# A change to a kernel

A Trainium2 kernel in raw Bass. Each change is traced through the code before it is run; then its result is given, and at the end why.

## The inputs

From the reference program:

~~~python
D_MODEL = 1024
BATCH = 1
SEQ = 512
DEPTH = 1
HEAD_DIM = 64
NSA_HEADS = 8
NSA_KV_GROUPS = 2
FOX_HEADS = 8
ROT_DIM = HEAD_DIM // 4
ROPE_THETA = 500000.0
CMP_BLOCK = 32
CMP_STRIDE = 16
SEL_BLOCK = 64
N_SEL = 8
WINDOW = 512
Q_BLOCK = 128
N_EXPERTS = 32
TOP_K = 4
D_FF = D_MODEL
SWIGLU_ALPHA = 1.702
SWIGLU_LIMIT = 7.0
MOE_BLOCK = 128
NORM_EPS = 1e-6
NEG = -1e30
FORCE_BONUS = 1e4
NSA_Q = NSA_HEADS * HEAD_DIM
NSA_KV = NSA_KV_GROUPS * HEAD_DIM
NSA_GATE = NSA_HEADS * 3
FOX_W = FOX_HEADS * HEAD_DIM
IN_SIZES = [NSA_Q, NSA_KV, NSA_KV, NSA_KV, NSA_KV, NSA_KV, NSA_KV, NSA_GATE, FOX_W, FOX_W, FOX_W, FOX_HEADS, D_MODEL, D_MODEL]
IN_COLS = sum(IN_SIZES)
IN_SPLITS = [int(v) for v in np.cumsum(IN_SIZES)[:-1]]
kernel_name = 'hybrid_nsa_fox_moe_block'
_drawn_inputs = setup_inputs
def setup_inputs(seed: int = 0) -> dict:
    key = jax.random.key(seed)
    ks = jax.random.split(key, 20)
    L, D, E, F = DEPTH, D_MODEL, N_EXPERTS, D_FF
    nrm = lambda k, shape: jax.random.normal(k, shape, jnp.float32)
    return {
        'x': nrm(ks[0], (BATCH, SEQ, D)),
        'positions': jax.random.randint(ks[1], (BATCH, 1), 0, 1024, jnp.int32) + jnp.arange(SEQ, dtype=jnp.int32)[None, :],
        'norm1_g': 1.0 + 0.02 * nrm(ks[2], (L, D)),
        'w_in': nrm(ks[3], (L, D, IN_COLS)) * D ** -0.5,
        'cmp_pos_emb': 0.1 * nrm(ks[4], (L, 2, CMP_BLOCK, HEAD_DIM)),
        'cmp_w1': nrm(ks[5], (L, 2, CMP_BLOCK * HEAD_DIM, HEAD_DIM)) * (CMP_BLOCK * HEAD_DIM) ** -0.5,
        'cmp_w2': nrm(ks[6], (L, 2, HEAD_DIM, HEAD_DIM)) * HEAD_DIM ** -0.5,
        'fox_f_bias': 2.0 + 0.5 * nrm(ks[7], (L, FOX_HEADS)),
        'w_proj_nsa': nrm(ks[8], (L, NSA_Q, D)) * NSA_Q ** -0.5,
        'w_proj_fox': nrm(ks[9], (L, FOX_W, D)) * FOX_W ** -0.5,
        'w_out': nrm(ks[10], (L, D, D)) * D ** -0.5,
        'norm2_g': 1.0 + 0.02 * nrm(ks[11], (L, D)),
        'router_w': nrm(ks[12], (L, D, E)) * D ** -0.5,
        'router_b': 0.01 * nrm(ks[13], (L, E)),
        'expert_w1': nrm(ks[14], (L, E, D, 2 * F)) * D ** -0.5,
        'expert_b1': 0.01 * nrm(ks[15], (L, E, 2 * F)),
        'expert_w2': nrm(ks[16], (L, E, F, D)) * F ** -0.5,
        'expert_b2': 0.01 * nrm(ks[17], (L, E, D)),
        'norm_f_g': 1.0 + 0.02 * nrm(ks[18], (D,)),
    }
def setup_inputs(seed=0):
    import zlib
    import numpy as np
    out = dict(_drawn_inputs(seed))
    spreads = {}
    factors = {'expert_b1': 8.0, 'expert_b2': 8.0, 'norm_f_g': 2.908}
    for name, (base, spread) in spreads.items():
        noise = np.random.default_rng([zlib.crc32(name.encode()), seed]).standard_normal(out[name].shape)
        drawn = base * np.exp(spread * noise) if base else spread * noise
        out[name] = __import__('jax').numpy.asarray(drawn.astype(out[name].dtype))
    for name, factor in factors.items():
        out[name] = (out[name] * factor).astype(out[name].dtype)
    return out
~~~

## The kernel

This version passes the check below. Parts that the changes do not touch are left out, as marked.

~~~python
from contextlib import ExitStack
import numpy as np
import concourse.bass as bass
from concourse import mybir
F32 = mybir.dt.float32
BF16 = mybir.dt.bfloat16
F16 = mybir.dt.float16
I32 = mybir.dt.int32
ALU = mybir.AluOpType
ACT = mybir.ActivationFunctionType
AX = mybir.AxisListType
P = 128
S = 512
D = 1024
NT = S // P
NK = D // P
DH = 64
NH = 8
G = 2
HPG = NH // G
CB, CS = 32, 16
NC = (S - CB) // CS + 1
ROT = DH // 4
E = 32
TOPK = 4
F = D
TG = 32
NG = 3
CAP = NG * TG
# ... lines 30 to 35 left out
EARLY, FIRST = NT - 1, 2 * TG
HOT_PARTS = {EARLY - 1: ((0, 4), (4, E)), EARLY: ((0, 4), (4, 16), (16, E))}
# ... lines 38 to 45 left out
N_VW = P + NH * 3 + NH
NCP = 32
P_OFF = {3: 0, 2: 512, 0: 896, 1: 1024}
P_LEN = 1280
# ... lines 50 to 60 left out
    def link(self, ins):
        ins.then_inc(self.sem, 1)
        self.n += 1
        self.eng.wait_ge(self.sem, self.turn + self.n)
    def enter(self, i, per):
        self.turn, self.first, self.per = i * per, self.n, per
# ... lines 67 to 81 left out
        self.bank = dict(names)
        self.at = {}
# ... lines 84 to 104 left out
def hybrid_block(nc, x, positions, norm1_g, w_in, cmp_pos_emb, cmp_w1, cmp_w2, fox_f_bias, w_proj_nsa,
                 w_proj_fox, w_out, norm2_g, router_w, router_b, expert_w1, expert_b1, expert_w2,
                 expert_b2, norm_f_g, rope_freqs, out):
    with ExitStack() as ctx:
        def sb(name, shape, dt=F32):
            return ctx.enter_context(nc.sbuf_tensor(name, shape, dt))
        def sem(name):
            return ctx.enter_context(nc.semaphore(name))
# ... lines 113 to 117 left out
        ring = sb("ring", [P, 12, 2048])
# ... lines 119 to 135 left out
        w_fox = staged(0, 3, NK, P)
        xs = sb("xs", [P, NT, D])
# ... lines 138 to 143 stand in the diff
        oT_nsa = sb("oT_nsa", [P, PAIRS, S])
        oT_fox = sb("oT_fox", [P, PAIRS, S])
        kT_sel_all = sb("kT_sel", [P, G, S])
        kT_win_all = sb("kT_win", [P, G, S])
# ... lines 148 to 154 left out
        def decay_of(h, t):
            w = P * (t + 1)
            if h == 0:
                return decay_hi[:, P_OFF[t]:P_OFF[t] + w]
            return decay_hi[:, P_LEN:P_LEN + w] if t == 1 else decay_lo[:, P_OFF[t]:P_OFF[t] + w]
# ... lines 160 to 175 stand in the diff
        v_cmp = sb("v_cmp", [G * NCP, P])
        gates = sb("gates", [P, NH * 3, NT])
        g1 = sb("g1", [P, NK])
        f_bias = sb("f_bias", [P, NH])
# ... lines 180 to 191 left out
        ps = ctx.enter_context(nc.psum_tensor("ps", [P, 8, 512], F32))
# ... lines 193 to 201 left out
        small_loaded = sem("small_loaded")
        pos_loaded = sem("pos_loaded")
        w_kv_loaded = sem("w_kv_loaded")
        w_small_loaded = sem("w_small_loaded")
        w_cmp_loaded = sem("w_cmp_loaded")
# ... lines 207 to 221 left out
        x_normed = sem("x_normed")
# ... lines 223 to 249 left out
        pT_hi_ready = sem("pT_hi_ready")
        decay_of_ready = sem("decay_of_ready")
# ... lines 252 to 259 stand in the diff
        qk_f = qk[:, :, :].rearrange("p a s -> p (a s)")
        gate_sig = [qk[:, 2 * b:2 * b + 2, :] for b in range(2)]
        b_rows = pT_f[:, 0:UP_B + DOWN_B]
# ... lines 263 to 269 stand in the diff
        w_r = v_sel[:, :, :].rearrange("p a b -> p (a b)")[:, 0:NK * E].rearrange("p (c e) -> p c e", c=NK)
        rt = [kk[:, g, :].rearrange("p (a t e) -> p a t e", a=4, t=NT) for kk in (kT_sel_all, kT_win_all) for g in range(G)]
# ... lines 272 to 274 left out
        value = v_sel[:, :, :].rearrange("p a b -> p (a b)")[:, NK * E:2 * NK * E].bitcast(F16).rearrange(
# ... lines 276 to 280 left out
        earlier, ones = (v_win[:, n, :].bitcast(F16)[:, 0:P] for n in range(2))
# ... lines 282 to 285 left out
        ss2, rs2, tmp3, tmp4, n_over, r_sum = (small2[:, 96 + 4 * n:100 + 4 * n] for n in range(6))
# ... lines 287 to 292 left out
        now_x, now_half, now_quarter = ([idx[:, 3 * E + 2 * n + b:3 * E + 2 * n + b + 1] for b in range(2)] for n in range(3))
        half_of, quarter_of = v_win[:, 3, 108:109], v_win[:, 3, 109:110]
        extra = v_fox[0:1, 3, :].bitcast(I32)
# ... lines 296 to 302 stand in the diff
            return [v[:, 1024 * n:1024 * n + 1024] for n in range(v.shape[1] // 1024)]
        oTn_f = oT_nsa[:, :, :].rearrange("p a s -> p (a s)")
# ... lines 305 to 310 left out
        yb = [v[:, 0:768] for v in halves(hT_f[:, 2048:4096])]
# ... lines 312 to 315 left out
        idx_q = pc_f[:, 0:NG * E].bitcast(I32).rearrange("p (e g) -> p e g", g=NG)
# ... lines 317 to 322 left out
        HC, HC_FIRST, FIRST_X, SLOTS_AT, SECOND_X = 0, 3, 2, 6, 7
# ... lines 324 to 332 left out
        def table_of(e, end):
            return ps[0:CAP, 0 if end <= HOT_PARTS[EARLY][0][1] else 1, 4 * e:4 * end].rearrange("p (e v) -> p e v", v=4)
# ... lines 335 to 337 left out
        def bias_of(e, first, n):
            col = b_cols[:, first:first + n].rearrange("p (k e) -> p k e", e=E)
            return col[:, :, e:e + 1] if isinstance(e, int) else col[:, :, bass.ds(e, 1)]
        now_b = cmp_one[:, :, :, :].rearrange("p a b c -> p (a b c)")
        up_now, down_now = (now_b[:, 32 * n:32 * n + w // TG].unsqueeze(2) for n, w in enumerate((UP_B, DOWN_B)))
# ... lines 343 to 361 stand in the diff
        router_loaded = sem("router_loaded")
        mix_full = sem("mix_full")
        mix_sig = sem("mix_sig")
        mix_free = sem("mix_free")
        mix_used = sem("mix_used")
        out_full = sem("out_full")
# ... lines 368 to 377 left out
        x2_stored = sem("x2_stored")
        pos_full = sem("pos_full")
        hot_ready = sem("hot_ready")
        table_full = sem("table_full")
        rows_ready = sem("rows_ready")
        parts_taken = sem("parts_taken")
        bias_turned = sem("bias_turned")
# ... lines 385 to 389 left out
        table_stored, last_table_stored = sem("table_stored"), sem("last_table_stored")
        idx_ready = sem("idx_ready")
        slabs_loaded = [sem("slabs_loaded%d" % b) for b in range(6)]
# ... lines 393 to 398 stand in the diff
        count_taken = sem("count_taken")
        spread_full = sem("spread_full")
# ... lines 401 to 416 left out
        ov_pe = sem("ov_pe")
        ov_dve = sem("ov_dve")
        ov_act = sem("ov_act")
        ov_y = sem("ov_y")
# ... lines 421 to 430 left out
        def _(sp):
# ... lines 432 to 505 left out
            def load_mix(c, b):
                w, s = w_mix[b], w_mix_loaded[b]
                for a in range(G):
                    src = w_proj_nsa[0].rearrange("(a i d) n -> a d i n", a=G, d=DH)[a]
                    sp.dma_start(w["pn"][a * DH:(a + 1) * DH, :, :], src[:, :, bass.ds(P * c, P)]).then_inc(s, 16)
                src = w_proj_fox[0].rearrange("(k p) n -> p k n", p=P)
                sp.dma_start(w["pf"][:, :, :], src[:, :, bass.ds(P * c, P)]).then_inc(s, 16)
# ... lines 513 to 515 left out
            for q in range(4):
                rows = b_rows[TG * q:TG * q + TG, :]
                sp.dma_start(rows[:, 0:UP_B].rearrange("e (n m) -> e n m", n=2),
                             expert_b1[0].rearrange("e (n j m) -> j e n m", n=2, j=4)[q]).then_inc(b_loaded, 16)
                sp.dma_start(rows[:, UP_B:UP_B + 512], expert_b2[0][:, q % 2 * 512:q % 2 * 512 + 512]).then_inc(b_loaded, 16)
                sp.dma_start(rows[:, UP_B + 512:], expert_b2[0][:, 256 * q:256 * q + 256]).then_inc(b_loaded, 16)
# ... lines 522 to 526 left out
            sp.dma_start(g2, norm2_g[0].rearrange("(c p) -> p c", p=P), allow_slow_non_contiguous=True)\
# ... lines 528 to 547 stand in the diff
                sp.dma_start(x2_d[1 + t * P:1 + (t + 1) * P, :], xs[:, t, :]).then_inc(x2_stored, 16)
# ... lines 549 to 584 stand in the diff
                    load_pair(e, u)
            def load_w2(e):
                for u in range(2):
                    sp.wait_ge(w2_used, 4 * (e - 1) + 2 * u + 2)
                    load_pair(e, NK // 2 + u)
            def load_last_w2():
                for s in range(NK // 2):
# ... lines 592 to 603 stand in the diff
            with sp.Fori(0, MAX_EXTRA) as o:
                with sp.If(total > o):
                    e = sp.value_load(extra[0:1, bass.ds(o, 1)], min_val=0, max_val=E - 1)
                    sp.wait_ge(w2_used, 4 * E - 2)
                    sp.wait_ge(ov_act, 2 * o + 2)
                    sp.sem_inc(sp_took, 1)
                    for c in range(NK):
                        src = expert_w1[0].rearrange("e (p c) n -> e p c n", p=P)[bass.ds(e, 1), :, c, :]
                        sp.dma_start(ring[:, c, :], src.rearrange("e p n -> (e p) n")).then_inc(ov_w, 16)
                    for c in range(4):
                        src = expert_w2[0].rearrange("e (p s k) n -> e p s (k n)", p=P, k=2)[bass.ds(e, 1), :, c, :]
                        sp.dma_start(ring[:, NK + c, :], src.rearrange("e p n -> (e p) n")).then_inc(ov_w, 16)
                    sp.wait_ge(ov_y, 32 * o + 32)
                    sp.sem_inc(sp_took, 1)
            for b in range(2):
                sp.wait_ge(y_stored[b], 32 * E // 2)
            for t in range(NT):
                sp.dma_start(y_in[t][:, 0, :], x2_d[1 + t * P:1 + (t + 1) * P, :]).then_inc(rows_loaded[t], 16)
# ... lines 622 to 626 left out
        def _(pool):
# ... lines 628 to 699 left out
            for j in range(1, PAIRS):
# ... lines 701 to 707 stand in the diff
                step.link(pool.memset(quarter_at[TG * q:TG * q + TG, :], float(4 * S + q)))
# ... lines 709 to 729 left out
            for t in range(EARLY):
                rooted_power(t)
            def first_gather(n, end, rows):
                pool.indirect_dma_start(out=xg[0][0:end, :], out_offset=None, in_=table_d[0:rows, :],
# ... lines 734 to 740 stand in the diff
            pool.wait_ge(last_table_stored, 16)
# ... lines 742 to 746 left out
            def gathered(b):
                for g in range(NG):
                    pool.indirect_dma_start(out=xg_rows[b][:, 256 * g:256 * g + 256], out_offset=None, in_=table_quarter,
                                            in_offset=bass.IndirectOffsetOnAxis(ap=now_q[b][:, g:g + 1], axis=0),
                                            bounds_check=4 * S - 1, oob_is_err=False).then_inc(xg_loaded[b], 16)
# ... lines 752 to 755 left out
            def scattered(b, count, halves=True):
                if halves:
                    scattered_halves(b)
                pool.indirect_dma_start(out=x2_quarter, out_offset=bass.IndirectOffsetOnAxis(ap=now_quarter[b], axis=0),
                                        in_=yb[b][:, 512:768], in_offset=None, bounds_check=4 * (S + 1) - 1, oob_is_err=False,
                                        compute_op=ALU.add).then_inc(y_stored[b], 16)
                pool.wait_ge(y_stored[b], 32 * count)
            def scattered_halves(b):
                pool.indirect_dma_start(out=x2_half, out_offset=bass.IndirectOffsetOnAxis(ap=now_half[b], axis=0),
                                        in_=yb[b][:, 0:512], in_offset=None, bounds_check=2 * (S + 1) - 1, oob_is_err=False,
                                        compute_op=ALU.add).then_inc(y_stored[b], 16)
            pool.wait_ge(idx_ready, 3)
# ... lines 768 to 770 left out
            def block(e, b, more, count):
# ... lines 772 to 780 left out
                if not (isinstance(count, int) and count == 0):
                    take(y_ready, e)
                    now_scatter(e - 1, o)
# ... lines 784 to 791 stand in the diff
            block(E - 3, 1, True, E // 2 - 1)
# ... lines 793 to 805 left out
            pool.sem_inc(ov_over, 1)
            with pool.Fori(0, MAX_EXTRA) as o:
                with pool.If(total > o):
                    for b in range(2):
# ... lines 810 to 822 stand in the diff
        def _(act):
            def evacuated(fills, name, ops):
                b, n = fills(name)
                act.wait_ge(work_full[b], n + 1)
                for out_ap, at, *scale in ops:
                    src = at(work(b))
# ... lines 829 to 831 left out
            for t in range(NT):
                act.wait_ge(rows_loaded[t], 16)
                act.activation(xn[:, t, :], xs[:, t, :], ACT.Square, accum_out=ss1[:, t:t + 1]).then_inc(squares, 1)
            act.wait_ge(third_root, 1)
            act.activation(xn[:, 2, :], xs[:, 2, :], ACT.Copy, scale=rs1[:, 2:3]).then_inc(third_normed, 1)
            pre = PreFills()
            act.wait_ge(small_loaded, 16)
            for c in range(0, NK, 2):
                b, n = pre("hT%d" % c)
                act.wait_ge(work_full[b], n + 1)
                act.activation(hT[:, c, :], work(b), ACT.Copy, scale=g1[:, c:c + 1]).then_inc(work_free[b], 1)
# ... lines 843 to 878 left out
            def take_gates(c):
                take_gate(pre, c, 0, "gn%d" % c)
                take_gate(pre, c, 1, "gf%d" % c)
# ... lines 882 to 947 left out
            def fox(j, last):
# ... lines 949 to 957 left out
                else:
                    take_q(f, "fk", k_fox, 1.0)
                    act.sem_inc(fox_qk_ready, 1)
# ... lines 961 to 963 left out
            for c in range(NK):
                act.wait_ge(mix_used, c + 1)
                act.activation(gate_sig[c % 2], gate_raw[:, c, :, :], ACT.Sigmoid).then_inc(mix_sig, 1)
            act.wait_ge(mix_used, NK + 2)
            for u in range(2 * NT):
# ... lines 969 to 971 left out
                act.activation(junk, xs[:, t, half], ACT.Square, accum_out=ss_half[:, u:u + 1]).then_inc(squares, 1)
                act.wait_ge(x2T_full, u + 1)
                m = 4 if u < 2 * NT - 1 else 2
                act.activation(x2T[u % 2][:, 0:m, :], turned_x2(u, 0, m).rearrange("p (c m) -> p c m", c=m), ACT.Copy)\
# ... lines 976 to 985 stand in the diff
                act.wait_ge(gt_ready, e + 1)
                act.activation(sg_b, gt_b, ACT.Sigmoid, scale=ALPHA).then_inc(sg_ready, 1)
            def take_y(e, b, k):
# ... lines 989 to 995 stand in the diff
                ins.then_inc(y_ready, 1)
# ... lines 997 to 1007 left out
            for n, (cols, signal) in enumerate(((slice(0, 512), y_half_ready), (slice(512, 768), y_ready))):
                act.wait_ge(w2_used, 4 * E - 3 + n)
                act.activation(yb[1][:, cols], y_last[:, cols], ACT.Copy, scale=gate_y[:, n, E - 1:E]).then_inc(signal, 1)
            act.wait_ge(extra_ready, 1)
            total = act.value_load(extra[0:1, NX:NX + 1], min_val=0, max_val=MAX_EXTRA)
            act.sem_inc(ov_act, 2)
# ... lines 1014 to 1038 left out
        def _(pe):
# ... lines 1040 to 1359 left out
            def turn_first_x(n=0):
                first, end = ((0, FIRST), (FIRST, CAP))[n]
                w, to = end - first, (ps[:, FIRST_X, :], ps[:, SECOND_X, 256:512])[n]
                every = xg[0][first:end, :].rearrange("a (m c) -> a c m", c=NK)
                pe.wait_ge(xg_loaded[0], 16 * n + 16)
                for c in range(NK):
                    ins = pe.transpose(to[:, c * w:(c + 1) * w], every[:, c, :], ident[first:end, first:end])
                ins.then_inc(xT_full, 1)
            for u in range(2 * NT):
                t, n = u // 2, u % 2
# ... lines 1370 to 1376 stand in the diff
                    if u == 2 * NT - 1 and k == 0:
                        fill_table(EARLY - 1, 0)
# ... lines 1379 to 1386 left out
                    if u == 2 * EARLY and k == 6:
                        count_earlier(EARLY - 1)
                    if u == 2 * NT - 1 and k == 6:
# ... lines 1390 to 1411 stand in the diff
                for q in range(4):
                    at = c % 2 * D + (q % 2) * 512
                    ins = pe.matmul(ps[TG * q:TG * q + TG, bank, :], gT[b][:, q // 2, c, :], rows[:, at:at + 512],
                                    start=(c == 0 and bank == Y_BANK), stop=(c == NK - 1), tile_position=(0, TG * q),
# ... lines 1416 to 1450 left out
            def expert(e, b):
# ... lines 1452 to 1455 left out
                def used(c, ins):
                    ins.then_inc(w1_used, 1)
# ... lines 1458 to 1464 stand in the diff
                    if c == 0:
                        turn_x2(2 * NT - 1)
                    if c == 1:
                        route(2 * NT - 1)
                    if c == 3:
# ... lines 1470 to 1495 stand in the diff
                pe.wait_ge(b_last_ready, 2)
                for n, w in enumerate((512, 256)):
                    pe.matmul(ps[:, Y_LAST + n, 0:w], ident[:, :], b_last[n], start=True, stop=False, skip_group_check=True)
# ... lines 1499 to 1511 left out
            with pe.Fori(0, MAX_EXTRA) as o:
                with pe.If(total > o):
# ... lines 1514 to 1518 left out
                    ins.then_inc(ov_pe, 1)
                    pe.wait_ge(ov_now, 6 * o + 2)
                    spread_rows(4, 4, 2, ov_row[0:CAP, 0:2]).then_inc(ov_pe, 1)
                    pe.wait_ge(ov_xg, 16 * o + 16)
                    *_, ins = turned_x(0)
# ... lines 1524 to 1530 stand in the diff
        @block.vector
        def _(dve):
            step = Steps(dve, dve_step)
            def take(semaphore, value):
                dve.wait_ge(semaphore, value)
                dve.sem_inc(dve_took, 1)
# ... lines 1537 to 1744 left out
            def spread_up(e, at):
                dve.tensor_copy(up_now, bias_of(e, 0, UP_B)).then_inc(up_taken, 1)
                dve.wait_ge(up_taken, at + 1)
                dve.transpose(blocks(b_up), up_now.broadcast_to([P, UP_B // TG, TG])).then_inc(b_up_ready, 1)
            def spread_down(e, at):
                dve.tensor_copy(down_now, bias_of(e, UP_B, DOWN_B)).then_inc(down_taken, 1)
                dve.wait_ge(down_taken, at + 1)
                dve.transpose(blocks(b_down), down_now.broadcast_to([P, DOWN_B // TG, TG])).then_inc(b_down_ready, 1)
            def turn_bias(c):
                if c == 2:
                    dve.wait_ge(b_loaded, 16 * 12)
                    dve.transpose(blocks(b_cols), blocks(b_rows)).then_inc(bias_turned, 1)
                elif c == 4:
                    dve.wait_ge(bias_turned, 1)
                    spread_up(0, 0)
            for c in range(NK):
                b = c % 2
                take(mix_sig, c + 1)
# ... lines 1763 to 1769 stand in the diff
            dve.wait_ge(consts2, 4)
            def add_x(u):
                t, n = u // 2, u % 2
                dve.wait_ge(out_full, u + 1)
                sl = xs[:, t, n * 512:(n + 1) * 512]
                dve.tensor_tensor(sl, sl, ps[:, u, :], ALU.add).then_inc(x2_ready, 1)
# ... lines 1776 to 1781 left out
            def refined(t):
# ... lines 1783 to 1786 left out
                dve.tensor_tensor(rs2[:, one], tmp3[:, one], tmp4[:, one], ALU.mult).then_inc(rs2_ready, 1)
# ... lines 1788 to 1829 left out
            def mark(t, part):
                first, end = HOT_PARTS[t][part] if t in HOT_PARTS else (0, E)
                wide = [P, end - first, CAP]
                dve.tensor_tensor(one_hot[:, first:end, :], slot_no.unsqueeze(1).broadcast_to(wide),
                                  placed_at[:, t, first:end].unsqueeze(2).broadcast_to(wide), ALU.is_equal).then_inc(hot_ready, 1)
            def take_first(n):
                some = slice(*((0, FIRST), (FIRST, CAP))[n])
                dve.wait_ge(table_full, (EARLY, EARLY + 2)[n])
                dve.tensor_scalar(idx_x[some, n:n + 1], table_of(0, 1)[some, :, 0], -1.0, float(S), ALU.mult, ALU.add).then_inc(idx_ready, 1)
            def take_first_x(n):
                groups = slice(*((0, FIRST // TG), (FIRST // TG, NG))[n])
                wide = [P, NK, groups.stop - groups.start, TG]
                src = (ps[:, FIRST_X, :], ps[:, SECOND_X, 256:512])[n]
                dve.wait_ge(xT_full, n + 1)
# ... lines 1844 to 1852 stand in the diff
                yield dve.scalar_tensor_tensor(to, to, 1.0 / PIECE, parts[0], ALU.mult, ALU.add)
# ... lines 1854 to 1866 stand in the diff
                for n, ins in enumerate(joined(row_of[:, 1, :], [split[:, :, v] for v in range(1, 4)])):
                    if n:
                        ins.then_inc(rows_ready, 1)
                    else:
                        step.link(ins)
            add_x(0)
            add_x(1)
            for t in range(NT):
# ... lines 1875 to 1887 left out
                if t:
                    dve.wait_ge(table_full, HOT_FIRST[t])
# ... lines 1890 to 1892 left out
                if t == EARLY - 1:
# ... lines 1894 to 1897 left out
                    mark(t, 1)
# ... lines 1899 to 1909 stand in the diff
                dve.tensor_scalar(to_quarter, quarters_, 4.0, quarter_of, ALU.mult, ALU.add).then_inc(signal, 1)
            def after_first():
                dve.wait_ge(table_full, NT + 5)
                at = [ps[:, SLOTS_AT, E * n:E * (n + 1)] for n in range(4)]
                slot_rows(idx_half, idx_quarter, at[0], at[2], idx_ready)
                for n in range(2):
                    dve.tensor_copy(gate_y[:, n, :], at[2 * n + 1]).then_inc(idx_ready, 1)
# ... lines 1917 to 1940 left out
            def take_x(e, b, landed):
                dve.wait_ge(xg_loaded[b], landed)
                dve.transpose(xT[b], by_chunk(xg_rows[b])).then_inc(xg_taken, 1)
                dve.wait_ge(xg_taken, e)
                dve.tensor_tensor(xT[b], xT[b], g2k.unsqueeze(1).unsqueeze(3).broadcast_to([P, NG, NK, TG]), ALU.mult)\
                   .then_inc(xT_ready, 1)
# ... lines 1947 to 1954 left out
            def expert(e, b, landed):
# ... lines 1956 to 1965 left out
                dve.sem_inc(hc_free, 1)
# ... lines 1967 to 1979 left out
            def spread_last():
                dve.tensor_copy(now_b[:, 64:64 + DOWN_B // TG].unsqueeze(2), bias_of(E - 1, UP_B, DOWN_B)).then_inc(down_taken, 1)
                dve.wait_ge(down_taken, E - 1)
                for n, blocks_ in enumerate((slice(0, 16), slice(16, 24))):
                    dve.transpose(blocks(b_last[n]), now_b[:, 64 + blocks_.start:64 + blocks_.stop].unsqueeze(2).broadcast_to(
# ... lines 1985 to 1994 stand in the diff
            with dve.Fori(0, E // 2 - 1) as i:
                for b, e, landed in ((1, 2 * i + 1, gather * i + gather + 32), (0, 2 * i + 2, gather * i + 2 * gather)):
# ... lines 1997 to 2004 left out
            with dve.Fori(0, MAX_EXTRA) as o:
                with dve.If(total > o):
# ... lines 2007 to 2012 left out
                    dve.tensor_scalar(ov_at, placed_at[:, :, bass.ds(e, 1)].rearrange("p t a -> p (t a)"),
                                      ov_s[:, bass.ds(o, 1)], None, ALU.subtract).then_inc(ov_part, 1)
# ... lines 2015 to 2101 left out
~~~

## The check

Each version is built for the chip and then run in the instruction-level simulator with its race detector on. The run must end, and the outputs must be finite and agree with the reference within bounds. A version can fail by a data race, a semaphore race, a deadlock, NaN or inf, wrong values, a read of memory that it has not written, or a refusal by the build. The simulator fills memory that was never written with NaN and refuses most reads of bytes that still belong to an earlier tile. The race detector takes semaphore waits and drains, with what follows from them, as order. Queue order serves between TensorE's matmuls and transposes, except in the row-tile case below; on another engine it does not order a compute instruction's write after an earlier compute instruction's read, whatever the distance. It also counts as data races, when nothing orders them, two engines on one PSUM bank and 32-partition quadrant, reads included; two matmuls from different row tiles of one tiling mode into one bank and quadrant; and two Pool instructions in which different Q7 cores both read or both write the same 16 partitions, the cores being counted from each operand's start partition. A wait on an engine's compute instruction covers its earlier compute instructions. Most reads of SBUF or PSUM bytes last written under another tensor's name are refused, padding included.

## Change 1, to the kernel above

~~~diff
--- before.py
+++ after.py
@@ -138,6 +138,7 @@
         hT = sb("hT", [P, NK, S])
         mixT = sb("mixT", [P, NK, S])
         mix_f = mixT[:, :, :].rearrange("p a b -> p (a b)")
+        mix_t = mix_f.rearrange("p (t k m) -> p t k m", t=NT, k=NK)
         probs = mix_f[:, 0:2 * P_LEN].rearrange("p (a b) -> p a b", a=2)
         ropeT = mix_f[:, 2 * P_LEN:2 * P_LEN + S]
         xn = mix_f.rearrange("p (t d) -> p t d", t=NT)
@@ -160,16 +161,16 @@
         def causal(h, t):
             return mask[:, S - P * (t + 1):S]
         v_fox = sb("v_fox", [P, NT, P])
-        pT = sb("pT", [P, 2, P_LEN])
-        pT_f = pT[:, :, :].rearrange("p a b -> p (a b)")
+        rope_pT = sb("rope_pT", [P, 2 * S + 2 * P_LEN])
+        rope_cos, rope_sin = (rope_pT[:, S * n:S * n + S] for n in range(2))
+        pT_f = rope_pT[:, 2 * S:]
+        pT = pT_f.rearrange("p (a b) -> p a b", a=2)
         kv_c = pT_f[:, 0:4 * S].rearrange("p (k g s) -> p k g s", k=2, g=G)
         pcT = sb("pcT", [P, S])
         pc = sb("pc", [P, NT, 2, NCP])
         mask = sb("mask", [P, S])
         cmp_neg = sb("cmp_neg", [P, NT, 2, NCP])
         cmp_one = sb("cmp_one", [P, NT, 2, NCP])
-        rope_cos = sb("rope_cos", [P, S])
-        rope_sin = sb("rope_sin", [P, S])
         ident = sb("ident", [P, P])
         swap = sb("swap", [P, P])
         kT_cmp = sb("kT_cmp", [P, G * NCP])
@@ -252,8 +253,8 @@
         o_free = sem("o_free")
         fox_qk_ready = sem("fox_qk_ready")
         fox_v_ready = sem("fox_v_ready")
-        table_d = nc.dram_tensor("table", (S + 1, D), F32, kind="Internal").ap()
-        x2_d = nc.dram_tensor("x2", (S + 1 + CAP, D), F32, kind="Internal").ap()
+        table_d = nc.dram_tensor("table", (S, D), F32, kind="Internal").ap()
+        x2_d = nc.dram_tensor("x2", (S + 1, D), F32, kind="Internal").ap()
         w_mix = [{"pn": staged(1024 * b, PAIRS, P), "pf": staged(1024 * b + 512, PAIRS, P)} for b in range(2)]
         w_o = [stage[:, 4096 + D * k:4096 + D * (k + 1)] for k in range(NK)]
         hT_f = hT[:, :, :].rearrange("p a s -> p (a s)")
@@ -263,7 +264,7 @@
         b_cols = pT_f[:, UP_B + DOWN_B:2 * (UP_B + DOWN_B)]
         b_down = pT_f[:, 0:DOWN_B]
         b_last = [pT_f[:, DOWN_B:DOWN_B + 512], pcT[:, 0:256]]
-        xn2 = hT_f.rearrange("p (t d) -> p t d", t=NT)
+        xn2 = hT_f[:, 0:2 * D].rearrange("p (t d) -> p t d", t=2)
         x2T = [oT_fox[:, b, :].rearrange("p (c m) -> p c m", c=4) for b in range(2)]
         junk = oT_nsa[:, 3, :]
         one_hot = qk_f[:, 0:E * CAP // 2].bitcast(F16).rearrange("p (e s) -> p e s", e=E)
@@ -296,7 +297,6 @@
         row_of, row_pad = v_fox[0:CAP, 0, 0:2 * E].rearrange("p (v e) -> p v e", v=2), v_fox[0:CAP, 0, 2 * E:3 * E]
         gate_y = v_fox[:, 1, 0:2 * E].rearrange("p (n e) -> p n e", n=2)
         split = v_fox[0:CAP, 2, :].rearrange("p (e v) -> p e v", v=4)
-        zero_sb = hT_f[0:CAP, 3 * D:4 * D]
         ov = [mix_f[:, 1024 * n:1024 * n + NX * E].rearrange("p (o e) -> p o e", o=NX) for n in range(2)]
         ov_o, ov_e, ov_s = (cmp_neg[:, :, :, :].rearrange("p a b c -> p (a b c)")[:, NX * n:NX * n + NX] for n in range(3))
         def halves(v):
@@ -343,19 +343,20 @@
         def blocks(v):
             return v.rearrange("p (k m) -> p k m", m=TG)
         xs_f = xs[:, :, :].rearrange("p t d -> p (t d)")
-        RESIDUAL = 6
-        W1_FIRST, W1_SECOND, W1_LATER = (0, 1, 2, 3), (4, 5, 2, RESIDUAL), (4, 5, 2, 3)
+        W1_FIRST, W1_LATER = (0, 1, 2, 3), (4, 5, 2, 3)
         W2_SLOTS, W2_LAST = (0, 1), W1_LATER[0:2]
         def pair_slot(k):
-            return xs_f if k == RESIDUAL else ring[:, 2 * k:2 * k + 2, :].rearrange("p c n -> p (c n)")
-        def w1_slots(e):
-            return {0: W1_FIRST, 1: W1_SECOND}.get(e, W1_LATER) if isinstance(e, int) else W1_LATER
+            return ring[:, 2 * k:2 * k + 2, :].rearrange("p c n -> p (c n)")
         def slab(k, h):
             return pair_slot(k)[:, 2048 * h:2048 * h + 2048]
         def last_load(s):
             return (last_loaded if s % 2 else slabs_loaded)[s // 2], 16
-        def up_slab(k, h, j):
-            return slab(k, h).rearrange("p (n j m) -> p n j m", n=2, j=4)[:, :, j, :]
+        def slabs_of(slots):
+            return [slab(k, h) for k in slots for h in range(2)]
+        def up_slab(rows, j):
+            return rows.rearrange("p (n j m) -> p n j m", n=2, j=4)[:, :, j, :]
+        FIRST_SLABS = slabs_of(W1_FIRST[0:2]) + [hT_f[:, 2 * D:4 * D], rope_pT[:, 0:2 * D], mix_f[:, 0:2 * D], xs_f[:, 0:2 * D]]
+        LONE = 4
         w_mix_loaded = [sem("w_mix_loaded%d" % b) for b in range(2)]
         w_o_loaded = sem("w_o_loaded")
         b_loaded = sem("b_loaded")
@@ -393,6 +394,7 @@
         w1_used = sem("w1_used")
         w2_used = sem("w2_used")
         now_ready = sem("now_ready")
+        lone_loaded = [(w_kv_loaded, 16), (w_small_loaded, 32), (w_cmp_loaded, 96), (small_loaded, 16)]
         xg_loaded = [sem("xg_loaded%d" % b) for b in range(2)]
         xT_full = sem("xT_full")
         xg_taken = sem("xg_taken")
@@ -528,20 +530,21 @@
               .then_inc(router_loaded, 16)
             sp.dma_start(g2k, norm2_g[0].rearrange("(p c) -> p c", p=P)).then_inc(router_loaded, 16)
             sp.dma_start(r_bias, router_b[0:1, :].partition_broadcast(P)).then_inc(router_loaded, 16)
-            sp.dma_start(table_d[S:S + 1, :], zero_sb[0:1, :]).then_inc(table_stored, 16)
-            sp.dma_start(x2_d[S + 1:, :], zero_sb).then_inc(x2_stored, 16)
             def load_pair(e, u):
                 if u < NK // 2:
                     src = expert_w1[0].rearrange("e (p u c) n -> e p u (c n)", p=P, c=2)
                 else:
                     src = expert_w2[0].rearrange("e (p u c) n -> e p u (c n)", p=P, c=4)
                 at = u % (NK // 2)
-                slot = w1_slots(e)[u] if u < NK // 2 else W2_SLOTS[at]
+                slot = (W1_FIRST if isinstance(e, int) and e == 0 else W1_LATER)[u] if u < NK // 2 else W2_SLOTS[at]
                 src = src[bass.ds(e, 1), :, at, :] if not isinstance(e, int) else src[e:e + 1, :, at, :]
                 sp.dma_start(pair_slot(slot), src.rearrange("e p n -> (e p) n")).then_inc(slabs_loaded[u], 16)
+            def load_lone(c):
+                src = expert_w1[0].rearrange("e (p c) n -> e p c n", p=P)[0, :, c, :]
+                sp.dma_start(FIRST_SLABS[c], src).then_inc(lone_loaded[c - LONE][0], 16)
             def store_table(t):
                 sp.wait_ge(x_normed, NT + t)
-                sp.dma_start(table_d[t * P:(t + 1) * P, :], xn2[:, t, :]).then_inc(
+                sp.dma_start(table_d[t * P:(t + 1) * P, :], xn2[:, t % 2, :]).then_inc(
                     table_stored if t < EARLY else last_table_stored, 16)
             def store_x2(t):
                 sp.wait_ge(x2_ready, 2 * t + 2)
@@ -549,36 +552,30 @@
             b, n = Fills(N_FOX_LAST, FOX_LAST)("gf")
             sp.wait_ge(work_full[b], n + 1)
             load_pair(0, 0)
+            load_lone(4)
+            sp.wait_ge(bias_turned, 1)
+            load_lone(5)
             sp.wait_ge(mix_sig, NK)
-            for u in range(1, 3):
-                load_pair(0, u)
+            load_pair(0, 1)
+            load_pair(1, 2)
             sp.wait_ge(mix_full, NK)
-            load_pair(0, 3)
-            for t in range(NT - 1):
+            load_pair(1, 3)
+            for t in range(EARLY):
                 store_x2(t)
                 store_table(t)
+                if t == 1:
+                    sp.wait_ge(out_full, 4)
+                    load_lone(6)
+                    sp.wait_ge(x2_stored, 16 * 2)
+                    load_lone(7)
             sp.wait_ge(out_full, 2 * NT)
-            for u in range(2):
-                sp.wait_ge(slabs_loaded[u], 16)
             load_pair(1, 0)
-            store_table(NT - 1)
-            store_x2(NT - 1)
+            store_table(EARLY)
+            store_x2(EARLY)
             load_pair(1, 1)
-            sp.wait_ge(x2_stored, 16 * (NT + 1))
-            sp.wait_ge(slabs_loaded[3], 16)
-            sp.wait_ge(xg_loaded[0], 32)
-            load_pair(1, 3)
             for u in range(2):
                 sp.wait_ge(w1_used, 2 * u + 2)
                 load_pair(0, NK // 2 + u)
-            sp.wait_ge(w1_used, 6)
-            load_pair(1, 2)
-            sp.wait_ge(w1_used, 8)
-            sp.wait_ge(slabs_loaded[3], 32)
-            load_pair(2, 3)
-            for u in range(3):
-                sp.wait_ge(w1_used, NK + 2 * u + 2)
-                load_pair(2, u)
             def load_w1(e):
                 for u in range(NK // 2):
                     sp.wait_ge(w1_used, NK * (e - 1) + 2 * u + 2)
@@ -592,12 +589,13 @@
                     src = expert_w2[0].rearrange("e (p s c) n -> e p s (c n)", p=P, c=2)[E - 1:E, :, s, :]
                     sp.wait_ge(w1_used, NK * (E - 1) + s // 2 * 2 + 2)
                     sp.dma_start(slab(W2_LAST[s // 2], s % 2), src.rearrange("e p n -> (e p) n")).then_inc(*last_load(s))
+            load_w1(2)
             load_w2(1)
             with sp.Fori(2, E - 1) as e:
                 load_w1(e + 1)
                 load_w2(e)
             load_last_w2()
-            sp.wait_ge(x2_stored, 16 * (NT + 1))
+            sp.wait_ge(x2_stored, 16 * NT)
             sp.dma_start(gf_b, norm_f_g.unsqueeze(0).partition_broadcast(P)).then_inc(pos_loaded, 16)
             sp.wait_ge(extra_ready, 1)
             total = sp.value_load(extra[0:1, NX:NX + 1], min_val=0, max_val=MAX_EXTRA)
@@ -701,7 +699,6 @@
                 take(max_ready, 4 * PAIRS + 2 * j)
                 decays(j)
             pool.wait_ge(mix_used, 1)
-            step.link(pool.memset(zero_sb, 0.0))
             for q in range(4):
                 step.link(pool.memset(half_of[TG * q:TG * q + TG, :], float(2 * (S + 1) + q % 2)))
                 step.link(pool.memset(quarter_of[TG * q:TG * q + TG, :], float(4 * (S + 1) + q)))
@@ -734,7 +731,7 @@
                                         in_offset=bass.IndirectOffsetOnAxis(ap=idx_x[0:end, n:n + 1], axis=0),
                                         bounds_check=rows - 1, oob_is_err=False).then_inc(xg_loaded[0], 16)
             pool.wait_ge(idx_ready, 1)
-            pool.wait_ge(table_stored, 16 * NT)
+            pool.wait_ge(table_stored, 16 * EARLY)
             first_gather(0, FIRST, EARLY * P)
             rooted_power(EARLY)
             pool.wait_ge(idx_ready, 2)
@@ -784,8 +781,8 @@
                     take(now_y_ready, 2 * e)
                     scattered(o, count)
             block(0, 0, True, 0)
-            pool.wait_ge(x2_stored, 16 * (NT + 1))
-            pool.wait_ge(idx_ready, 7)
+            pool.wait_ge(x2_stored, 16 * NT)
+            pool.wait_ge(idx_ready, 8)
             with pool.Fori(0, E // 2 - 2) as i:
                 block(2 * i + 1, 1, True, i + 1)
                 block(2 * i + 2, 0, True, i + 1)
@@ -810,13 +807,16 @@
                         pool.wait_ge(y_stored[b], 32 * E // 2)
                     take(ov_now, 6 * o + 6)
                     pool.indirect_dma_start(out=xg[0][0:CAP, :], out_offset=None, in_=table_d,
-                                            in_offset=bass.IndirectOffsetOnAxis(ap=now_x[0][0:CAP, :], axis=0))\
+                                            in_offset=bass.IndirectOffsetOnAxis(ap=now_x[0][0:CAP, :], axis=0),
+                                            bounds_check=S - 1, oob_is_err=False)\
                         .then_inc(ov_xg, 16)
                     take(ov_act, 2 * o + 4)
                     pool.indirect_dma_start(out=x2_half, out_offset=bass.IndirectOffsetOnAxis(ap=now_half[0], axis=0),
-                                            in_=yb[0][:, 0:512], in_offset=None, compute_op=ALU.add).then_inc(ov_y, 16)
+                                            in_=yb[0][:, 0:512], in_offset=None, bounds_check=2 * (S + 1) - 1, oob_is_err=False,
+                                            compute_op=ALU.add).then_inc(ov_y, 16)
                     pool.indirect_dma_start(out=x2_quarter, out_offset=bass.IndirectOffsetOnAxis(ap=now_quarter[0], axis=0),
-                                            in_=yb[0][:, 512:768], in_offset=None, compute_op=ALU.add).then_inc(ov_y, 16)
+                                            in_=yb[0][:, 512:768], in_offset=None, bounds_check=4 * (S + 1) - 1, oob_is_err=False,
+                                            compute_op=ALU.add).then_inc(ov_y, 16)
                     take(ov_y, 32 * o + 32)
                     pool.sem_inc(ov_over, 1)
         @block.scalar
@@ -976,10 +976,9 @@
                    .then_inc(x2T_ready, 1)
                 if n:
                     act.wait_ge(rs2_ready, t + 1)
-                    if t == NT - 1:
-                        act.wait_ge(table_stored, 16 * NT)
-                        act.wait_ge(x2_stored, 16 * NT)
-                    act.activation(xn2[:, t, :], xs[:, t, :], ACT.Copy, scale=rs2[:, t:t + 1]).then_inc(x_normed, 1)
+                    if t >= 2:
+                        act.wait_ge(table_stored, 16 * 2)
+                    act.activation(xn2[:, t % 2, :], xs[:, t, :], ACT.Copy, scale=rs2[:, t:t + 1]).then_inc(x_normed, 1)
                     act.wait_ge(shifted, t + 1)
                     act.activation(expd[:, t, :], expd[:, t, :], ACT.Exp).then_inc(expd_ready, 1)
             def sigmoid(e):
@@ -989,7 +988,7 @@
                 act.wait_ge(y_summed, e + 1)
                 if not (isinstance(k, int) and k == 0):
                     act.wait_ge(y_stored[b], 32 * k)
-                act.wait_ge(idx_ready, 7)
+                act.wait_ge(idx_ready, 8)
                 for n, cols in enumerate((slice(0, 512), slice(512, 768))):
                     gate = gate_y[:, n, e:e + 1] if isinstance(e, int) else gate_y[:, n, bass.ds(e, 1)]
                     ins = act.activation(yb[b][:, cols], b_down[:, cols], ACT.Copy, scale=gate)
@@ -1370,7 +1369,7 @@
                 for k in range(NK):
                     if u == 0:
                         pe.wait_ge(mix_used, 2 + k + 1)
-                    ins = pe.matmul(ps[:, u, :], mixT[:, k, t * P:(t + 1) * P], w_o[k][:, n * 512:(n + 1) * 512],
+                    ins = pe.matmul(ps[:, u, :], mix_t[:, t, k, :], w_o[k][:, n * 512:(n + 1) * 512],
                                     start=(k == 0), stop=(k == NK - 1))
                     if k == NK - 1:
                         ins.then_inc(out_full, 1)
@@ -1390,22 +1389,24 @@
                         turn_first_x()
                     if u == 2 * NT - 1 and k == 7:
                         fill_table(EARLY - 1, 1)
-            def spread_slots():
+            def spread_slots(n):
+                first, end = ((0, HOT_PARTS[EARLY][0][1]), (HOT_PARTS[EARLY][0][1], E))[n]
+                pe.wait_ge(parts_taken, n + 1)
                 for g in range(NG):
                     for q in range(4):
-                        ins = pe.matmul(ps[TG * q:TG * q + TG, SECOND_X, g * E:(g + 1) * E],
-                                        ident[0:CAP, TG * g:TG * g + TG], split[:, :, 0], start=True, stop=True,
+                        ins = pe.matmul(ps[TG * q:TG * q + TG, (FIRST_X, SECOND_X)[n], g * E + first:g * E + end],
+                                        ident[0:CAP, TG * g:TG * g + TG], split[:, first:end, 0], start=True, stop=True,
                                         tile_position=(0, TG * q))
                 ins.then_inc(spread_full, 1)
             def wide(c):
                 return c.rearrange("p (n m) -> p n m", n=2)
-            def up(b, slots, loaded, used, hc=HC, groups=range(NG)):
+            def up(b, slabs, loaded, used, hc=HC, groups=range(NG)):
                 for c in range(NK):
                     loaded(c)
                     for g in groups:
                         for j in range(4):
                             ins = pe.matmul(wide(ps[TG * j:TG * j + TG, hc + g, :]), xT[b][:, g, c, :],
-                                            up_slab(slots[c // 2], c % 2, j),
+                                            up_slab(slabs[c], j),
                                             start=(c == 0), stop=(c == NK - 1), tile_position=(0, TG * j))
                     used(c, ins)
             def down_halves(b, c, rows, bank=Y_BANK):
@@ -1458,7 +1459,8 @@
                     if isinstance(e, int) and e == 1 and c == NK // 2:
                         spread_rows(SLOTS_AT, 0, 2 * E, row_of.rearrange("p v e -> p (v e)")).then_inc(table_full, 1)
                 pe.wait_ge(xT_ready, e + 2)
-                up(b, w1_slots(e), lambda c: pe.wait_ge(slabs_loaded[c // 2], 16 * e + 16) if c % 2 == 0 else None, used)
+                up(b, slabs_of(W1_LATER),
+                   lambda c: pe.wait_ge(slabs_loaded[c // 2], 16 * e + (16 if c < LONE else 0)) if c % 2 == 0 else None, used)
                 second(e - 1, 1 - b)
             def first_expert():
                 def between(c, ins):
@@ -1470,26 +1472,33 @@
                         count_earlier(EARLY)
                     if 4 <= c <= 6:
                         fill_table(EARLY, c - 4)
+                    if c == 5:
+                        spread_slots(0)
                     if c == 6:
                         turn_first_x(1)
                 def used(c, ins):
                     ins.then_inc(w1_used, 1)
                     if c == 1:
-                        pe.wait_ge(parts_taken, 1)
-                        spread_slots()
+                        spread_slots(1)
                     if c == 4:
                         fill_gates()
+                def first_loaded(c):
+                    if c >= LONE:
+                        loaded, value = lone_loaded[c - LONE]
+                        pe.wait_ge(loaded, value + 16)
+                    elif c % 2 == 0:
+                        pe.wait_ge(slabs_loaded[c // 2], 16)
                 pe.wait_ge(xT_ready, 1)
-                up(0, w1_slots(0), lambda c: pe.wait_ge(slabs_loaded[c // 2], 16) if c % 2 == 0 else None, between,
+                up(0, FIRST_SLABS, first_loaded, between,
                    HC_FIRST, range(FIRST // TG))
                 pe.wait_ge(xT_ready, 2)
-                up(0, w1_slots(0), lambda c: None, used, HC_FIRST, range(FIRST // TG, NG))
+                up(0, FIRST_SLABS, lambda c: None, used, HC_FIRST, range(FIRST // TG, NG))
             def second(e, b):
                 pe.wait_ge(gT_ready, e + 1)
                 if not (isinstance(e, int) and e == 0):
                     pe.wait_ge(y_ready, e)
                 else:
-                    pe.wait_ge(idx_ready, 7)
+                    pe.wait_ge(idx_ready, 8)
                 down(b, W2_SLOTS, lambda s: pe.wait_ge(slabs_loaded[(NK + s) // 2], 16 * e + 16) if s % 2 == 0 else None,
                      lambda s, ins: ins.then_inc(w2_used, 1))
             def second_last(b):
@@ -1524,7 +1533,7 @@
                     ins.then_inc(ov_pe, 1)
                     pe.wait_ge(ov_dve, 4 * o + 1)
                     pe.wait_ge(ov_w, 192 * o + 192)
-                    up(0, W1_FIRST, lambda c: None, lambda c, ins: ins.then_inc(ov_pe, 1) if c == NK - 1 else None)
+                    up(0, slabs_of(W1_FIRST), lambda c: None, lambda c, ins: ins.then_inc(ov_pe, 1) if c == NK - 1 else None)
                     pe.wait_ge(ov_dve, 4 * o + 3)
                     down(0, (4, 5), lambda s: None, lambda s, ins: ins.then_inc(ov_pe, 1) if s == 3 else None)
                     pe.wait_ge(ov_act, 2 * o + 4)
@@ -1763,7 +1772,8 @@
                 dve.wait_ge(mix_full, c + 1)
                 dve.tensor_tensor(gate_sig[b], gate_sig[b], ps[:, 4 * b + 2:4 * b + 4, :], ALU.mult).then_inc(mix_free, 1)
                 dve.wait_ge(mix_free, c + 3)
-                dve.tensor_tensor(mixT[:, c, :], gate_sig[b][:, 0, :], gate_sig[b][:, 1, :], ALU.add).then_inc(mix_used, 1)
+                sig = [gate_sig[b][:, n, :].rearrange("p (t m) -> p t m", t=NT) for n in range(2)]
+                dve.tensor_tensor(mix_t[:, :, c, :], sig[0], sig[1], ALU.add).then_inc(mix_used, 1)
                 turn_bias(c)
             dve.wait_ge(router_loaded, 64)
             dve.tensor_tensor(w_r, w_r, g2.unsqueeze(2).broadcast_to([P, NK, E]), ALU.mult).then_inc(w_r_ready, 1)
@@ -1844,9 +1854,11 @@
                 dve.tensor_tensor(xT[0][:, groups, :, :].rearrange("p g c m -> p c g m"),
                                   src.rearrange("p (c g m) -> p c g m", c=NK, g=wide[2]),
                                   g2k.unsqueeze(2).unsqueeze(3).broadcast_to(wide), ALU.mult).then_inc(xT_ready, 1)
-            def take_quarters():
-                dve.wait_ge(spread_full, 1)
-                dve.tensor_scalar(idx_q.rearrange("p e g -> p g e"), ps[:, SECOND_X, 0:NG * E].rearrange("p (g e) -> p g e", g=NG),
+            def take_quarters(n):
+                some = slice(*((0, HOT_PARTS[EARLY][0][1]), (HOT_PARTS[EARLY][0][1], E))[n])
+                dve.wait_ge(spread_full, n + 1)
+                dve.tensor_scalar(idx_q.rearrange("p e g -> p g e")[:, :, some],
+                                  ps[:, (FIRST_X, SECOND_X)[n], 0:NG * E].rearrange("p (g e) -> p g e", g=NG)[:, :, some],
                                   -4.0, quarter_at, ALU.mult, ALU.add).then_inc(idx_ready, 1)
             def joined(to, parts):
                 yield dve.scalar_tensor_tensor(to, parts[2], 1.0 / PIECE, parts[1], ALU.mult, ALU.add)
@@ -1854,13 +1866,13 @@
             def valid_row(to, v, pad):
                 yield dve.tensor_scalar(pad, v, 0.5, pad_of, ALU.is_lt, ALU.mult)
                 yield dve.tensor_tensor(to, pad, v, ALU.subtract)
-            def take_parts():
-                dve.wait_ge(table_full, NT + 3)
-                step.link(dve.tensor_copy(split[:, HOT_PARTS[EARLY][0][1]:, :], table_of(HOT_PARTS[EARLY][0][1], E)))
-                step.link(dve.tensor_copy(split[:, 0:HOT_PARTS[EARLY][0][1], :], table_of(0, HOT_PARTS[EARLY][0][1])))
-                dve.sem_inc(parts_taken, 1)
+            def take_parts(n):
+                first, end = ((0, HOT_PARTS[EARLY][0][1]), (HOT_PARTS[EARLY][0][1], E))[n]
+                dve.wait_ge(table_full, NT + (1, 3)[n])
+                dve.tensor_copy(split[:, first:end, :], table_of(first, end)).then_inc(parts_taken, 1)
             def take_gates():
                 dve.wait_ge(table_full, NT + 4)
+                dve.wait_ge(parts_taken, 2)
                 step.link(dve.tensor_tensor(split[:, :, 1:4], split[:, :, 1:4], late_of(0, E), ALU.add))
                 for ins in valid_row(row_of[:, 0, :], split[:, :, 0], row_pad):
                     step.link(ins)
@@ -1899,11 +1911,13 @@
                     take_first_x(0)
                     add_x(2 * t + 3)
             take_first(1)
+            take_parts(0)
             mark(EARLY, 1)
             shift(EARLY)
             mark(EARLY, 2)
+            take_quarters(0)
             dve.tensor_copy(count, routed(EARLY, 2)).then_inc(count_taken, 1)
-            take_parts()
+            take_parts(1)
             take_first_x(1)
             def slot_rows(to_half, to_quarter, halves_, quarters_, signal):
                 dve.tensor_scalar(to_half, halves_, 2.0, half_of, ALU.mult, ALU.add).then_inc(signal, 1)
@@ -1985,10 +1999,11 @@
                         [P, blocks_.stop - blocks_.start, TG])).then_inc(b_last_ready, 1)
             gather = 16 * NG
             weigh(EARLY)
-            take_quarters()
+            take_quarters(1)
+            take_x(1, 1, gather)
+            take_gates()
+            dve.wait_ge(w1_used, NK)
             count_extra()
-            take_gates()
-            take_x(1, 1, gather)
             expert(0, 0, None)
             spread_up(1, 1)
             after_first()
~~~

### Trace

1. The diff, hunk by hunk.
 - `mix_t`: new view of `mixT`, columns (t k m).
 - `rope_pT`: one tensor for rope_cos, rope_sin and pT_f (1024 + 2560 columns).
 - `table_d` and `x2_d` lose the zero rows; `xn2` shrinks to two blocks in `hT_f[:, 0:2048]`; `zero_sb` goes.
 - `W1_SECOND` and `RESIDUAL` go; `FIRST_SLABS` and `LONE = 4` come.
 - `lone_loaded`: four reused semaphores with base values.
 - SP: `load_lone`, new load order, waits on `slabs_loaded` removed, `load_w1(2)`.
 - Pool: memset removed, `table_stored` value, idx_ready 8, bounds on the overflow DMAs.
 - ACT: `table_stored, 16 * 2` before `xn2`, idx_ready 8.
 - PE: `mix_t` operand, `spread_slots(n)` into bank 2 or 7, slabs lists, `first_loaded`.
 - DVE: mix output, `take_quarters(n)`, `take_parts(n)`, tail order, `wait_ge(w1_used, NK)`.

2. `mix_t`. DVE writes `mix_t[:, :, c, :]`, shape [P, 4, 128]; both inputs are viewed as [P, 4, 128]. PE reads `mix_t[:, t, k, :]`, 128 contiguous columns. After c = 7 every column is written. Token blocks 0 and 1 are `mix_f[:, 0:2048]`, read for u = 0..3. `sp.wait_ge(out_full, 4)` precedes `load_lone(6)` into exactly those columns. Closed.

3. `rope_pT`. Slab 5 is `rope_pT[:, 0:2048]`, i.e. both rope tables and `pT_f[:, 0:1024]`. `b_rows` is `pT_f[:, 0:1280]` (UP_B = 512, DOWN_B = 768). Is `b_rows` still needed? Its transpose increments `bias_turned`, and SP waits for 1. `b_cols` starts at 1280 and survives. `b_down` is `pT_f[:, 0:768]`: could DVE write it under slab 5? Its writer `spread_down` has no printed call before `expert(0, 0, None)`, and `dve.wait_ge(w1_used, NK)` stands before that. The location of `b_up` is left out.

4. Slabs 4 and 7. Slab 4 is `hT_f[:, 2048:4096]`; `xn2` now ends at 2048. `yb` lies in slab 4, but ACT writes it only after `y_summed`, later than the first expert's matmuls. Slab 7 is `xs_f[:, 0:2048]`, t = 0 and 1. SP has waited x_normed NT+2 in `store_table(1)`, so ACT has read both blocks, and PE's transposes precede ACT's copies by `x2T_full`. The stores are covered by `x2_stored, 32`. Closed.

5. `xn2` with two buffers. At t = 2 ACT waits `table_stored` 32. Only stores 0 and 1 can have incremented it, as store 2 waits for x_normed NT+3, which ACT gives after that wait. At t = 3 the value is already at least 32, and store 1 was covered at t = 2. Stores with t < 3 give 48 = 16 * EARLY for Pool. Closed.

6. `idx_ready`. take_first 1, 2; take_quarters(0) 3; take_quarters(1) 4; slot_rows 5, 6; gate_y 7, 8. So 8 is right for `yb`, `second(0)` and Pool. Pool's `idx_ready, 3` now means only experts 0 to 3 have indices. Expert 1 is gathered next, and `block(0, ...)` appears to fetch expert 2; both are below 4. What guards that block's refill of `xg[0]` is in left-out lines and is not judged.

7. `spread_slots(0)` at c == 5 waits `parts_taken` 1. DVE's `take_parts(0)` waits table_full NT+1 = 5, the same count as `take_first(1)`, given by fill part 0 at c = 4. Part 1 at c = 5 needs `mark(EARLY, 1)`, which DVE issues after `take_parts(0)`. No cycle. DVE's earlier reads of bank 2, `take_first_x(0)` among them, are ordered by the `parts_taken` 1 wait. Columns g*32 + 0..3 are read by `take_quarters(0)` after spread_full 1; the first group works in banks 3 and 4. `spread_slots(1)` in bank 7 comes after xT_ready 2. Expert 1 writes banks 0 to 2 only after `take_x(1)`, which follows `take_quarters(1)`. Closed.

8. `dve.wait_ge(w1_used, NK)`: PE's second pass needs parts_taken 2 and whatever `fill_gates` needs, and `weigh(EARLY)` precedes the wait. `take_gates` also comes before it. No printed cycle.

9. DRAM bounds. `table_d` has 512 rows; the overflow gather has `S - 1`, skipping the padding index. The x2 scatters have 2*513-1 and 4*513-1; padding begins at 2*513 and 4*513. The `rows` argument of the second `first_gather` is left out.

10. Slot loads. (0,0) goes to slot 0, (0,1) to slot 1, (1,2) to slot 2, (1,3) to slot 3, (1,0) to slot 4, (1,1) to slot 5. Slots 2 and 3 are filled at the points where expert 0's pairs used to be. For e = 1, PE waits 32 on `slabs_loaded[0..1]` and 16 on `[2..3]`; for e = 2, 48 and 32. The counts agree. `load_w1(2)` waits w1_used 10, 12, 14, 16 before reusing slots 4, 5, 2, 3. Bytes are safe.

11. Is the semaphore count itself safe? In the loop, `load_pair(e+1, u)` is issued after `w1_used` of expert e, so PE has already passed its wait for the earlier load. At the head, the old code had
 `for u in range(2): sp.wait_ge(slabs_loaded[u], 16)`
 before `load_pair(1, 0)`. The diff deletes it. Now SP issues `load_pair(0, 0)` (+16 on slabs_loaded[0]), later waits `out_full, 2 * NT`, then issues `load_pair(1, 0)` (+16 on the same semaphore).
 PE's consumer is `pe.wait_ge(slabs_loaded[c // 2], 16)` at c = 0 of `first_expert`, after the matmul that gives out_full 8 and after `xT_ready` 1. Nothing orders that wait before the second DMA.
 So with both loads possibly in flight, a value of 16 can be made of some engines' +1 from (0,0) and others' from (1,0). The Trainium skill (DMA page, why a DMA increments by 16) describes exactly this: two DMAs in flight on one semaphore let the wait pass before the first has landed.

12. Could another wait prove (0,0) landed? Between the two loads SP waits on bias_turned, mix_sig, mix_full, x2_ready, x_normed, out_full and x2_stored 32. None but `x2_stored` concerns a DMA, and that counts other DMAs. The same DMA page says strongly ordered increments follow earlier writes of the same engine, so silicon may well be safe when every transfer uses all 16 engines. The detector, however, takes semaphore waits and drains as order, and no wait names load (0,0). `slabs_loaded[1]` is the same: (0,1), then (1,1) after `store_table(EARLY)`, with PE's wait for 16 at c = 2. Its `x_normed` and `x2_ready` waits do not depend on PE's having passed the c = 2 wait. The race stands for both.

13. `lone_loaded`. Base values 16, 32, 96 and 16 are earlier totals; only `small_loaded` 16 is seen waited on, by ACT at the start. The other totals are in left-out lines. Each lone load is one DMA on its own semaphore, so no such mixing arises there.

14. Weighing. Layout, bank use, index counts and bounds close on the printed lines. The removed waits leave PE's `slabs_loaded[0] >= 16` open to increments of two unordered DMAs, on every schedule in which SP is not held until PE passes, and nothing holds it. It is met at the start of the first expert. The forecast is a semaphore race; the remaining doubt is whether the detector credits the intervening `x2_stored` wait.

Verdict before the run: it fails with a semaphore race (chance of passing: 23 in 100).

### Result

The version passed the check. It also gave the right result on a Trainium2 chip.

## Why change 1 passed

A near version failed with a data race:

~~~text
PsumBankConflict: PSUM bank conflict (core 0): PE WRITE(ps) and the earlier DVE READ(ps) both use PSUM bank 7, partitions 0-31, and nothing orders them: the earlier instruction is DVE instruction #611 and engine PE is only synchronized with DVE instructions through #610.
[cut]
~~~

From that version to this one:

~~~diff
--- before.py
+++ after.py
@@ -1395,5 +1395,5 @@
                 for g in range(NG):
                     for q in range(4):
-                        ins = pe.matmul(ps[TG * q:TG * q + TG, SECOND_X, g * E + first:g * E + end],
+                        ins = pe.matmul(ps[TG * q:TG * q + TG, (FIRST_X, SECOND_X)[n], g * E + first:g * E + end],
                                         ident[0:CAP, TG * g:TG * g + TG], split[:, first:end, 0], start=True, stop=True,
                                         tile_position=(0, TG * q))
@@ -1859,5 +1859,5 @@
                 dve.wait_ge(spread_full, n + 1)
                 dve.tensor_scalar(idx_q.rearrange("p e g -> p g e")[:, :, some],
-                                  ps[:, SECOND_X, 0:NG * E].rearrange("p (g e) -> p g e", g=NG)[:, :, some],
+                                  ps[:, (FIRST_X, SECOND_X)[n], 0:NG * E].rearrange("p (g e) -> p g e", g=NG)[:, :, some],
                                   -4.0, quarter_at, ALU.mult, ALU.add).then_inc(idx_ready, 1)
             def joined(to, parts):
~~~

The tightest place is where `take_quarters(0)` reads. DVE issues it straight after `mark(EARLY, 2)`. At c == 6 PE runs `fill_table(EARLY, 2)`, which needs that mark, and then `turn_first_x(1)`, which writes `ps[:, SECOND_X, 256:512]`, bank 7. It waits only for `xg_loaded[0]`.

In the near version `take_quarters(0)` read bank 7 too. The message fits: PE is synchronized through DVE #610, likely the mark, and #611 is likely `take_quarters(0)`. Different columns do not help. The check and the Trainium skill's PSUM page both guard by bank and quadrant.

`(FIRST_X, SECOND_X)[n]` moves part 0 to bank 2. DVE's earlier reads of that bank, `take_first_x(0)` among them, come before the `parts_taken` 1 that `spread_slots(0)` waits for. The first expert accumulates from bank 3 up. Expert 1 reuses bank 2 only after `pe.wait_ge(xT_ready, e + 2)`, given by `take_x(1, 1, gather)`, which follows both quarter reads.

The deleted waits on `slabs_loaded[0]` and `slabs_loaded[1]` are replaced in effect by `sp.wait_ge(x2_stored, 16 * 2)`. Both stores are issued after `load_pair(0, 0)` and `load_pair(0, 1)`, and 32 is their full count. By the DMA page each engine's increment lands after all its earlier writes, across queues, and 128 partitions use all 16 engines. That the detector credits this is inferred from the pass.

The trace in hindsight. Steps 11 and 12 went wrong. Step 12 set `x2_stored` aside because it "counts other DMAs" and concluded that "no wait names load (0,0)". It had just cited strongly ordered increments and did not apply them. The full count of later 16-engine stores shows that every engine has finished its part of (0,0) and (0,1), increments included, before `load_pair(1, 0)` is issued. Step 12 was also wrong that none of the other waits concerns a DMA: `store_table(2)` waits for an `x_normed` count that ACT gives only after `act.wait_ge(table_stored, 16 * 2)`, the full count of two more stores issued after both loads. The passing version has no such race.

Step 7's conclusion on bank 2 was right, but it never asked why part 0 avoids `SECOND_X`, and did not set `turn_first_x(1)` against `take_quarters(0)`.

Two counts were off by one. `store_table(t)` waits for `NT + t`, so store 1 waits for NT+1, where step 4 says NT+2, and store 2 waits for NT+2, where step 5 says NT+3. Both conclusions survive.

To carry over. When a wait on a DMA semaphore is deleted, check whether its transfer and a later one of the same queue both use all 16 engines, and whether the later one is waited for at its full count before the semaphore is reused. When a PSUM read is split into parts, check each part's bank against the other engine's next write to it, whatever the columns.
